# A change to a kernel

A Trainium2 kernel in Tile. Each change is traced through the code before it is run; then its result is given, and at the end why.

## The inputs

From the reference program:

~~~python
D_MODEL = 2048
BATCH = 1
SEQ = 512
DEPTH = 1
CHUNK = 64
Q_BLOCK = 128
EPS = 1e-6
SB_HEADS = 8
SB_HEAD_DIM = 128
SB_WIDTH = SB_HEADS * SB_HEAD_DIM
MLA_HEADS = 8
MLA_NOPE_DIM = 128
MLA_ROPE_DIM = 64
MLA_QK_DIM = MLA_NOPE_DIM + MLA_ROPE_DIM
MLA_V_DIM = 128
MLA_WIDTH = MLA_HEADS * MLA_V_DIM
Q_LORA_RANK = 512
KV_LORA_RANK = 256
ROPE_THETA = 10000.0
D_MIX = SB_WIDTH + MLA_WIDTH
IN_SPLITS = (SB_WIDTH, SB_WIDTH, SB_WIDTH, SB_WIDTH,
             Q_LORA_RANK, KV_LORA_RANK, MLA_ROPE_DIM, MLA_WIDTH)
D_IN = sum(IN_SPLITS)
kernel_name = 'hybrid_stickbreak_mla_block'
_drawn_inputs = setup_inputs
def setup_inputs(seed: int = 0) -> dict:
    key = jax.random.key(seed)
    ks = jax.random.split(key, 12)
    f32 = jnp.float32
    x = jax.random.normal(ks[0], (BATCH, SEQ, D_MODEL), f32)
    positions = jnp.broadcast_to(jnp.arange(SEQ, dtype=jnp.int32)[None, :], (BATCH, SEQ))
    pre_norm_w = 1.0 + 0.05 * jax.random.normal(ks[1], (DEPTH, D_MODEL), f32)
    w_in = jax.random.normal(ks[2], (DEPTH, D_MODEL, D_IN), f32) * D_MODEL ** -0.5
    q_norm_w = 1.0 + 0.05 * jax.random.normal(ks[3], (DEPTH, Q_LORA_RANK), f32)
    w_q_up = jax.random.normal(ks[4], (DEPTH, Q_LORA_RANK, MLA_HEADS * MLA_QK_DIM), f32) * Q_LORA_RANK ** -0.5
    kv_norm_w = 1.0 + 0.05 * jax.random.normal(ks[5], (DEPTH, KV_LORA_RANK), f32)
    w_kv_up = jax.random.normal(ks[6], (DEPTH, KV_LORA_RANK, MLA_HEADS * (MLA_NOPE_DIM + MLA_V_DIM)), f32) * KV_LORA_RANK ** -0.5
    w_out = jax.random.normal(ks[7], (DEPTH, D_MIX, D_MODEL), f32) * D_MIX ** -0.5
    post_norm_w = 1.0 + 0.05 * jax.random.normal(ks[8], (DEPTH, D_MODEL), f32)
    return {'x': x, 'positions': positions, 'pre_norm_w': pre_norm_w, 'w_in': w_in,
            'q_norm_w': q_norm_w, 'w_q_up': w_q_up, 'kv_norm_w': kv_norm_w, 'w_kv_up': w_kv_up,
            'w_out': w_out, 'post_norm_w': post_norm_w}
def setup_inputs(seed=0):
    import zlib
    import numpy as np
    out = dict(_drawn_inputs(seed))
    spreads = {}
    factors = {'q_norm_w': 8.0, 'kv_norm_w': 5.421}
    for name, (base, spread) in spreads.items():
        noise = np.random.default_rng([zlib.crc32(name.encode()), seed]).standard_normal(out[name].shape)
        drawn = base * np.exp(spread * noise) if base else spread * noise
        out[name] = __import__('jax').numpy.asarray(drawn.astype(out[name].dtype))
    for name, factor in factors.items():
        out[name] = (out[name] * factor).astype(out[name].dtype)
    return out
~~~

## The kernel

This version passes the check below.

~~~python
import math
from contextlib import ExitStack
import numpy as np
import concourse.bass as bass
import concourse.tile as tile
from concourse import mybir
from concourse._compat import with_exitstack
F32 = mybir.dt.float32
F32R = mybir.dt.float32r
BF16 = mybir.dt.bfloat16
I32 = mybir.dt.int32
AF = mybir.ActivationFunctionType
ALU = mybir.AluOpType
AX = mybir.AxisListType
PSUM = bass.MemoryType.PSUM
P = 128
S = 512
D = 2048
NK = D // P
NB = S // P
H = 8
EPS = 1e-6
NEG = -1.0e30
SB_SCALE = 1.0 / math.sqrt(128.0)
MLA_SCALE = 1.0 / math.sqrt(192.0)
MAGIC = 12582912.0
TWO_PI = 2.0 * math.pi
SIN_MAX = 3.1415925
SLOTS = {"g": 46, "q4": 4, "row": 6, "tr": 4, "t": 4, "gt": 2, "mv": 4, "qrt": 8}
N_RAW = 2
N_WARM = 10
N_HI = 3
def _bits(v, n):
    m, e = math.frexp(v)
    return math.ldexp(float(round(math.ldexp(m, n))), e - n)
def _parts(v, widths):
    out = []
    for n in widths:
        c = _bits(v, n)
        out.append(c)
        v -= c
    out.append(v)
    return out
@with_exitstack
def block(ctx: ExitStack, tc: tile.TileContext, a: dict):
    nc = tc.nc
    act, dve, pool, pe = nc.scalar, nc.vector, nc.gpsimd, nc.tensor
    const = ctx.enter_context(tc.tile_pool(name="const", bufs=1))
    gen = ctx.enter_context(tc.tile_pool(name="gen", bufs=1))
    dram = ctx.enter_context(tc.tile_pool(name="dram", bufs=1, space=bass.MemoryType.DRAM))
    ring = ctx.enter_context(tc.tile_pool(name="ring", bufs=N_RAW))
    tiny = ctx.enter_context(tc.tile_pool(name="tiny", bufs=16))
    psum = ctx.enter_context(tc.tile_pool(name="psum", bufs=4, space=PSUM))
    def g(name, dt=F32, tag="g"):
        return gen.tile([P, S], dt, tag=tag, name=name, bufs=SLOTS[tag])
    def bank(name, dt=F32):
        return psum.tile([P, S], dt, tag="ps", name=name, bufs=4)
    def zbank(name, dt=F32):
        return psum.tile([P, S], dt, tag="z", name=name, bufs=2)
    def tbank(name, dt=F32):
        return psum.tile([P, S], dt, tag="t", name=name, bufs=2)
    def sm(name):
        return g(name, tag="row")[:, :P]
    def tn(name, n=1):
        return tiny.tile([P, n], F32, tag="tiny", name=name)
    def load(out, in_):
        tc.keep_in_program_order(nc.sync.dma_start(out=out, in_=in_))
    def tokens(t, b):
        return t[:, b * P:(b + 1) * P]
    def split(hi, lo, src, scale=None, pin=False):
        if scale is None:
            i = act.copy(out=hi, in_=src)
            if pin:
                tc.keep_in_program_order(i)
            dve.tensor_tensor(out=lo, in0=src, in1=hi.bitcast(F32), op=ALU.subtract)
        else:
            act.activation(out=hi, in_=src, func=AF.Copy, scale=scale)
            dve.scalar_tensor_tensor(out=lo, in0=src, scalar=scale, in1=hi.bitcast(F32), op0=ALU.mult, op1=ALU.subtract)
    def weights(src, n):
        raw = ring.tile([P, 1024], F32, tag="raw", name="raw", bufs=N_RAW)
        load(out=raw[:, :n], in_=src)
        hi = ring.tile([P, 1024], F32R, tag="whi", name="whi", bufs=N_HI)
        lo = ring.tile([P, 1024], F32R, tag="wlo", name="wlo", bufs=N_HI)
        split(hi[:, :n], lo[:, :n], raw[:, :n])
        return hi, lo
    def small_weights(src, n, pin=False):
        raw = ring.tile([P, 768], F32, tag="mraw", name="mraw", bufs=1)
        pool.dma_start(out=raw[:, :n], in_=src)
        hi = ring.tile([P, 768], F32R, tag="mhi", name="mhi", bufs=1)
        lo = ring.tile([P, 768], F32R, tag="mlo", name="mlo", bufs=1)
        split(hi[:, :n], lo[:, :n], raw[:, :n], pin=pin)
        return hi, lo
    def mm(out, lhsT, rhs, start, stop, **kw):
        tc.keep_in_program_order(pe.matmul(out=out, lhsT=lhsT, rhs=rhs, start=start, stop=stop, **kw))
    def transpose(out, in_, identity):
        tc.keep_in_program_order(pe.transpose(out, in_, identity))
    def mm3(out, sth, stl, mvh, mvl, first, last, **kw):
        mm(out, sth, mvh, first, False, **kw)
        mm(out, sth, mvl, False, False, **kw)
        mm(out, stl, mvh, False, last, **kw)
    pre_w = const.tile([P, NK], F32, name="pre_w")
    nc.scalar.dma_start(out=pre_w, in_=a["pre_w"])
    mhalf = const.tile([P, NB], F32, name="mhalf")
    pool.memset(mhalf, -0.5)
    zero = const.tile([P, 1], F32, name="zero")
    pool.memset(zero, 0.0)
    warm = tn("warm")
    act.activation(out=warm, in_=zero, func=AF.Square)
    ones = const.tile([P, P], F32, name="ones")
    pool.memset(ones, 1.0)
    ident = const.tile([P, P], F32, name="ident")
    pool.affine_select(out=ident, in_=ones, compare_op=ALU.is_equal, fill=0.0, base=0, pattern=[[-1, P]], channel_multiplier=1)
    ident_r = const.tile([P, P], F32R, name="ident_r")
    zeros = sm("zeros")
    pool.memset(zeros, 0.0)
    m_sb = const.tile([P, P], F32, name="m_sb")
    pool.affine_select(out=m_sb, in_=zeros, compare_op=ALU.is_gt, fill=NEG, base=0, pattern=[[-1, P]], channel_multiplier=1)
    rstd_bc = const.tile([P, S], F32, name="rstd_bc")
    def rms_factor(name, ss, n, cols):
        m = tn(name + "_m", cols)
        dve.tensor_scalar(out=m, in0=ss, scalar1=1.0 / n, scalar2=EPS, op0=ALU.mult, op1=ALU.add)
        r = const.tile([P, cols], F32, name=name)
        pool.tensor_tensor(out=r, in0=m, in1=mhalf[:, :cols], op=ALU.pow)
        return r
    idle = g("idle", BF16)
    dve.memset(idle, 0.0)
    wb = zbank("warm_ps")
    for _ in range(N_WARM):
        mm(wb, idle[:, :P], idle, True, True)
    hh, hl = [], []
    ssx = const.tile([P, NB, 4], F32, name="ssx")
    x_pieces = [(b, i) for b in range(NB) for i in range(4)]
    def load_h(k, cuts=(slice(0, S),)):
        xk = g(f"xt{k}")
        hi, lo = g(f"hh{k}", F32R), g(f"hl{k}", F32R)
        hh.append(hi)
        hl.append(lo)
        for c in cuts:
            load(out=xk[:, c], in_=a["xt"][k][:, c])
            split(hi[:, c], lo[:, c], xk[:, c], scale=pre_w[:, k:k + 1])
            yield
    def square_x(n):
        for b, i in x_pieces[:n]:
            xx = g(f"xs{b}_{i}")
            load(out=xx, in_=a["x"][b * P:(b + 1) * P, i * S:(i + 1) * S])
            act.activation(out=xx, in_=xx, func=AF.Square, accum_out=ssx[:, b, i:i + 1])
        del x_pieces[:n]
    def group_proj(src, width, banks, first=False):
        cuts = [(0, 1), (1, 2)] if first else [(0, 2)]
        cuts += [(k, k + 2) for k in range(2, NK, 2)]
        for k0, k1 in cuts:
            parts = []
            if first:
                parts = [load_h(k, (slice(0, 256), slice(256, S)) if k == 0 else (slice(0, S),)) for k in range(k0, k1)]
                for p_ in parts:
                    next(p_)
            i, o = k0 // 2, (k0 % 2) * width
            wh, wl = weights(src[i, :, o:o + (k1 - k0) * width], (k1 - k0) * width)
            for p_ in parts:
                next(p_, None)
            for k in range(k0, k1):
                c = slice((k - k0) * width, (k - k0 + 1) * width)
                if first and k == 0:
                    for st, mv in ((hh, wh), (hl, wh), (hh, wl)):
                        for b in range(NB):
                            mm(banks[b][:, :width], tokens(st[k], b), mv[:, c], st is hh and mv is wh, False)
                    continue
                for b in range(NB):
                    mm3(banks[b][:, :width], tokens(hh[k], b), tokens(hl[k], b), wh[:, c], wl[:, c], k == 0, k == NK - 1)
                    yield
            if first and k0 >= 4:
                square_x(3)
    def column_proj(t, out):
        for half in range(2):
            wh, wl = weights(a["w_t"][t, half], 1024)
            for j in range(8):
                k = half * 8 + j
                c = slice(j * P, (j + 1) * P)
                mm3(out, wh[:, c], wl[:, c], hh[k], hl[k], k == 0, k == NK - 1)
                yield
    cq_banks = [zbank("cq") for _ in range(2)] + [tbank("cq") for _ in range(2)]
    for _ in group_proj(a["w_cq"], 512, cq_banks, first=True):
        pass
    pos_i = tiny.tile([P, NB], I32, tag="tinyi", name="pos_i", bufs=1)
    pool.dma_start(out=pos_i, in_=a["pos"])
    pos = tn("pos", NB)
    tc.keep_in_program_order(dve.tensor_copy(out=pos, in_=pos_i))
    freq = sm("freq")[:, :32]
    pool.dma_start(out=freq, in_=a["freq"])
    ang = sm("ang")
    for b in range(NB):
        tc.keep_in_program_order(dve.tensor_scalar(out=ang[:, b * 32:(b + 1) * 32], in0=freq, scalar1=pos[:, b:b + 1], scalar2=None, op0=ALU.mult))
    def rounded(src, scale, name):
        t = sm(name)
        dve.tensor_scalar(out=t, in0=src, scalar1=scale, scalar2=MAGIC, op0=ALU.mult, op1=ALU.add)
        dve.tensor_scalar(out=t, in0=t, scalar1=-MAGIC, scalar2=None, op0=ALU.add)
        return t
    def fma(out, x, c, y):
        dve.scalar_tensor_tensor(out=out, in0=x, scalar=c, in1=y, op0=ALU.mult, op1=ALU.add)
    def turns(n, unit, name):
        c1, c2, c3 = _parts(math.fmod(unit / TWO_PI, 1.0), (12, 12))
        t = sm(name)
        dve.tensor_scalar(out=t, in0=n, scalar1=c1, scalar2=None, op0=ALU.mult)
        w = rounded(t, 1.0, name + "w")
        dve.tensor_tensor(out=t, in0=t, in1=w, op=ALU.subtract)
        fma(t, n, c2, t)
        fma(t, n, c3, t)
        return t
    def reduced(r, name):
        w = rounded(r, 1.0 / TWO_PI, name)
        for p_ in _parts(TWO_PI, (12, 12)):
            fma(r, w, -p_, r)
    big = rounded(ang, 2.0 ** -20, "big")
    fma(ang, big, -2.0 ** 20, ang)
    f1 = turns(big, 2.0 ** 20, "f1")
    mid = rounded(ang, 2.0 ** -8, "mid")
    fma(ang, mid, -2.0 ** 8, ang)
    f2 = turns(mid, 2.0 ** 8, "f2")
    dve.tensor_tensor(out=f1, in0=f1, in1=f2, op=ALU.add)
    reduced(ang, "w1")
    fma(ang, f1, TWO_PI, ang)
    reduced(ang, "w2")
    dve.tensor_scalar(out=ang, in0=ang, scalar1=SIN_MAX, scalar2=-SIN_MAX, op0=ALU.min, op1=ALU.max)
    sin = sm("sin")
    tc.keep_in_program_order(act.activation(out=sin, in_=ang, func=AF.Sin))
    neg = sm("neg")
    dve.tensor_scalar(out=neg, in0=ang, scalar1=-1.0, scalar2=None, op0=ALU.mult)
    dve.tensor_tensor(out=ang, in0=ang, in1=neg, op=ALU.max)
    dve.tensor_scalar(out=ang, in0=ang, scalar1=-1.0, scalar2=math.pi / 2, op0=ALU.mult, op1=ALU.add)
    cos = sm("cos")
    act.activation(out=cos, in_=ang, func=AF.Sin)
    tabs = {}
    for nm, s in (("k", 1.0), ("q", MLA_SCALE)):
        ct = const.tile([P, NB, 2, 32], F32, name="cos_" + nm)
        st = const.tile([P, NB, 2, 32], F32, name="sin_" + nm)
        cv, sv = cos.rearrange("p (b f) -> p b f", b=NB), sin.rearrange("p (b f) -> p b f", b=NB)
        for half in range(2):
            dve.tensor_scalar(out=ct[:, :, half, :], in0=cv, scalar1=s, scalar2=None, op0=ALU.mult)
            dve.tensor_scalar(out=st[:, :, half, :], in0=sv, scalar1=s if half else -s, scalar2=None, op0=ALU.mult)
        tabs[nm] = (ct, st)
    ss = const.tile([P, NB], F32, name="ss")
    dve.tensor_reduce(out=ss, in_=ssx, axis=AX.X, op=ALU.add)
    rstd = rms_factor("rstd", ss, D, NB)
    rq_pos = const.tile([P, NB], F32, name="rq_pos")
    dve.tensor_scalar(out=rq_pos, in0=rstd, scalar1=SB_SCALE, scalar2=None, op0=ALU.mult)
    rq_neg = const.tile([P, NB], F32, name="rq_neg")
    dve.tensor_scalar(out=rq_neg, in0=rstd, scalar1=-SB_SCALE, scalar2=None, op0=ALU.mult)
    dve.tensor_copy(out=ident_r, in_=ident)
    q_w = const.tile([P, 4], F32, name="q_w")
    pool.dma_start(out=q_w, in_=a["q_w"])
    kv_w = const.tile([P, 2], F32, name="kv_w")
    pool.dma_start(out=kv_w, in_=a["kv_w"])
    def latent(banks, n, width, name):
        ssl = const.tile([P, NB], F32, name=name + "ss")
        cs = []
        for b in range(NB):
            c = g(f"{name}{b}")
            dve.tensor_scalar(out=c[:, :width], in0=banks[b][:, :width], scalar1=rstd[:, b:b + 1], scalar2=None, op0=ALU.mult)
            junk = g("junk", tag="tr")
            act.activation(out=junk[:, :n], in_=c[:, :n], func=AF.Square, accum_out=ssl[:, b:b + 1])
            cs.append(c)
        return cs, ssl
    def latent_scale(cs, r, n):
        for b in range(NB):
            dve.tensor_scalar(out=cs[b][:, :n], in0=cs[b][:, :n], scalar1=r[:, b:b + 1], scalar2=None, op0=ALU.mult)
    def latent_t(cs, c, new_bank, w, name):
        tp = new_bank("tpc")
        for b in range(NB):
            transpose(tokens(tp, b), cs[b][:, c * P:(c + 1) * P], ident)
        hi, lo = g(f"{name}h{c}", F32R), g(f"{name}l{c}", F32R)
        split(hi, lo, tp, scale=w[:, c:c + 1])
        return hi, lo
    done = {}
    def gate(t, name):
        ps = bank("gps")
        yield from column_proj(t, ps)
        gr = g(name, tag="gt")
        dve.tensor_tensor(out=gr, in0=ps, in1=rstd_bc, op=ALU.mult)
        sg = g("sg", tag="tr")
        act.activation(out=sg, in_=gr, func=AF.Sigmoid)
        dve.tensor_tensor(out=gr, in0=gr, in1=sg, op=ALU.mult)
        return gr
    def sb_values(grp):
        banks = [bank(f"v{grp}_{b}") for b in range(NB)]
        yield from group_proj(a["w_v"][grp], S, banks)
        out = []
        for b in range(NB):
            hi, lo = g(f"vh{grp}_{b}", F32R), g(f"vl{grp}_{b}", F32R)
            split(hi, lo, banks[b], scale=rstd[:, b:b + 1])
            out.append((hi, lo))
        return out
    def sb_queries(h):
        ps = bank("qp")
        yield from column_proj(h * 3, ps)
        qh, ql = g("qh", F32R, "q4"), g("ql", F32R, "q4")
        split(qh, ql, ps)
        return qh, ql
    def sb_keys(h):
        ps = bank("kp")
        yield from column_proj(h * 3 + 1, ps)
        kr = g("kr", tag="tr")
        dve.tensor_tensor(out=kr, in0=ps, in1=rstd_bc, op=ALU.mult)
        kh, kl = g("kh", F32R, "q4"), g("kl", F32R, "q4")
        split(kh, kl, kr)
        return kh, kl
    order = list(range(H, 2 * H)) + list(range(H))
    msplit = []
    last_mixed = {}
    def split_mixed():
        n = len(msplit)
        if n == 2 * H:
            return
        i = order[n]
        tag = "qrt" if n < 4 else "g"
        hi, lo = g(f"mxh{i}", F32R, tag), g(f"mxl{i}", F32R, tag)
        if i == H - 1:
            mx = last_mixed[0]
        else:
            mx = g("mx", tag="mv")
            pool.dma_start(out=mx, in_=mixed[i])
        split(hi, lo, mx)
        msplit.append((hi, lo))
    def out_mm(ps, b, c, wh, wl):
        mh, ml = msplit[c]
        mm3(ps, tokens(mh, b), tokens(ml, b), wh, wl, c == 0, c == 15)
    ssy = [const.tile([P, 5], F32, name=f"ssy{b}") for b in range(NB)]
    ypw = [[] for _ in range(NB)]
    y_tags = iter(["q4"] * 4 + ["row"] * 6 + ["gt"] * 2 + ["tr"] * 5)
    def out_piece(b, ps, pw):
        n = len(ypw[b])
        w = ps.shape[1]
        junk = zbank("junk")
        act.activation(out=junk[:, :w], in_=ps, func=AF.Square, scale=1.0 / math.sqrt(D), accum_out=ssy[b][:, n:n + 1])
        y = g(f"y{b}", tag=next(y_tags))[:, :w]
        dve.tensor_tensor(out=y, in0=ps, in1=pw, op=ALU.mult)
        ypw[b].append(y)
    def post_weight(gi):
        pw = g("pw", tag="tr")
        load(out=pw, in_=a["post_w"][0:1, gi * S:(gi + 1) * S].broadcast_to([P, S]))
        return pw
    w_tags = iter(["t"] * 4 + ["mv"] * 4 + ["g"] * 22)
    ws = []
    def resident_weights():
        raw = ring.tile([P, 1024], F32, tag="raw", name="raw", bufs=N_RAW)
        load(out=raw, in_=a["w_o"][3, len(ws) // 2])
        for j in range(2):
            hi, lo = g("woh", F32R, next(w_tags)), g("wol", F32R, next(w_tags))
            split(hi, lo, raw[:, j * S:(j + 1) * S])
            ws.append((hi, lo))
    def out_group(gi):
        banks = [bank(f"y{b}") for b in range(NB)]
        for i in range(8):
            wh, wl = weights(a["w_o"][gi, i], 1024)
            if i == 0:
                for _ in range(4):
                    split_mixed()
            if gi == 2 and i >= 3:
                resident_weights()
            for j in range(2):
                s_ = slice(j * S, (j + 1) * S)
                split_mixed()
                for b in range(NB):
                    out_mm(banks[b], b, i * 2 + j, wh[:, s_], wl[:, s_])
                    yield
        pw = post_weight(gi)
        for b in range(NB):
            out_piece(b, banks[b], pw)
    def filler():
        yield from group_proj(a["w_ckv"], 320, kv_banks)
        done["ckv",] = True
        for h in range(H):
            done["mgate", h] = yield from gate(24 + h, "mg")
        for h in range(H):
            if h % 4 == 0:
                done["v", h // 4] = yield from sb_values(h // 4)
            done["q", h] = yield from sb_queries(h)
            done["k", h] = yield from sb_keys(h)
            done["gate", h] = yield from gate(h * 3 + 2, "gt")
        for gi in range(3):
            yield from out_group(gi)
    steps = filler()
    taken = [0]
    def fill(n):
        for _ in range(n):
            next(steps, None)
        taken[0] += n
    def need(*key):
        while key not in done:
            fill(1)
        return done[key]
    def rotary_queries(grp, new_bank):
        ct, st = tabs["q"]
        shape = [P, 4, 2, 32]
        raw = ring.tile([P, 1024], F32, tag="raw", name="raw", bufs=N_RAW)
        load(out=raw, in_=a["w_qr"][grp])
        ws = []
        for i in range(2):
            tag = ("q4", "t")[grp]
            hi, lo = g("wqh", F32R, tag), g("wql", F32R, tag)
            split(hi, lo, raw[:, i * S:(i + 1) * S])
            ws.append((hi, lo))
        ps = [new_bank("qrp") for _ in range(2)]
        for c in range(4):
            if c == 0:
                fill(5)
            wh, wl = ws[c // 2]
            s_ = slice((c % 2) * 256, (c % 2 + 1) * 256)
            for b in range(NB):
                o = ps[b // 2][:, (b % 2) * 256:(b % 2 + 1) * 256]
                mm3(o, tokens(cq[c][0], b), tokens(cq[c][1], b), wh[:, s_], wl[:, s_], c == 0 and b % 2 == 0, c == 3 and b % 2 == 1,
                    skip_group_check=True)
        stacks = []
        for b in range(NB):
            x = ps[b // 2][:, (b % 2) * 256:(b % 2 + 1) * 256].rearrange("p (h s f) -> p h s f", h=4, s=2)
            uw = g("qru", tag="tr")
            u4, w4 = (uw[:, i * 256:(i + 1) * 256].rearrange("p (h s f) -> p h s f", h=4, s=2) for i in range(2))
            dve.tensor_tensor(out=u4, in0=x, in1=ct[:, b].unsqueeze(1).broadcast_to(shape), op=ALU.mult)
            dve.tensor_tensor(out=w4, in0=x[:, :, ::-1, :], in1=st[:, b].unsqueeze(1).broadcast_to(shape), op=ALU.mult)
            dve.tensor_tensor(out=uw[:, :256], in0=uw[:, :256], in1=uw[:, 256:], op=ALU.add)
            u3 = uw[:, :256].rearrange("p (h f) -> p h f", h=4)
            q2 = g("qst", F32R, "row")
            q4 = q2.rearrange("p (h s f) -> p h s f", h=4, s=2)
            split(q4[:, :, 0, :], q4[:, :, 1, :], u3)
            stacks.append(q2)
        return stacks
    def rotary_turn(stacks):
        out = []
        for h in range(4):
            tp = zbank("qtp", F32R)
            for b in range(NB):
                transpose(tokens(tp, b), tokens(stacks[b], h), ident_r)
            t = g("qrt", F32R, "qrt")
            act.copy(out=t, in_=tp.bitcast(F32))
            out.append(t)
            fill(2)
        return out
    cqs, ssq = latent(cq_banks, 512, 512, "cq")
    latent_scale(cqs, rms_factor("rcq", ssq, 512, NB), 512)
    kv_banks = [bank("ckv") for _ in range(NB)]
    fill(20)
    cq = []
    for c in range(4):
        cq.append(latent_t(cqs, c, tbank, q_w, "cqt"))
        fill(2)
    stacks = [rotary_queries(0, zbank), rotary_queries(1, tbank)]
    fill(2)
    qrs = rotary_turn(stacks[0])
    fill(4)
    qrs += rotary_turn(stacks[1])
    rb_ps = zbank("rb_ps")
    for b in range(NB):
        dg = sm("dg")
        dve.tensor_scalar(out=dg, in0=ident, scalar1=rstd[:, b:b + 1], scalar2=None, op0=ALU.mult)
        mm(tokens(rb_ps, b), ones, dg, True, True)
    act.copy(out=rstd_bc, in_=rb_ps)
    while ("ckv",) not in done:
        fill(1)
    ckvs, sskv = latent(kv_banks, 256, 320, "ckv")
    ct, st = tabs["k"]
    kst = []
    for b in range(NB):
        x = ckvs[b][:, 256:320].rearrange("p (s f) -> p s f", s=2)
        uw = g("kru", tag="tr")
        u, w = (uw[:, i * 64:(i + 1) * 64].rearrange("p (s f) -> p s f", s=2) for i in range(2))
        dve.tensor_tensor(out=u, in0=x, in1=ct[:, b], op=ALU.mult)
        dve.tensor_tensor(out=w, in0=x[:, ::-1, :], in1=st[:, b], op=ALU.mult)
        dve.tensor_tensor(out=u, in0=u, in1=w, op=ALU.add)
        ks = g("krs", F32R, "row")
        for i in range(2):
            split(ks[:, i * 64:(i + 1) * 64], ks[:, P + i * 64:P + (i + 1) * 64], uw[:, :64])
        kst.append(ks)
    latent_scale(ckvs, rms_factor("rckv", sskv, 256, NB), 256)
    def row_tiles(name):
        t0, t1, t2 = (g(name, tag="row") for _ in range(3))
        return [t0[:, 384:], t1[:, :256], t0[:, :384], t2]
    class Weighted:
        def __init__(self, rows, vals, c0):
            self.rows, self.vals, self.c0, self.av, self.t = rows, vals, c0, None, {}
        def turn(self, j):
            tp = tbank("tp")
            for b in range(j, NB):
                transpose(tokens(tp, b), self.rows[b][:, j * P:(j + 1) * P], ident)
            th, tl = g("th", F32R, "t"), g("tl", F32R, "t")
            if j == NB - 1:
                pool.memset(tokens(th, 2).bitcast(F32), 0.0)
                pool.memset(tokens(tl, 2).bitcast(F32), 0.0)
            split(th[:, j * P:], tl[:, j * P:], tp[:, j * P:])
            self.t[j] = th, tl
        def add(self, j):
            if j == 0:
                self.av = tbank("av")
            lo_col = min(j, 2) * P
            (th, tl), (vh, vl) = self.t.pop(j), self.vals[j]
            c = slice(self.c0, self.c0 + P)
            mm3(self.av[:, lo_col:], vh[:, c], vl[:, c], th[:, lo_col:], tl[:, lo_col:], j == 0, j == NB - 1)
        def finish(self, gt):
            out = g("mix", tag="tr")
            dve.tensor_tensor(out=out, in0=self.av, in1=gt, op=ALU.mult)
            return out
    def put_aside(i, t):
        pool.dma_start(out=mixed[i], in_=t)
    def mla_values(pair):
        wh, wl = small_weights(a["w_kvv"][pair], 512)
        out = []
        for b in range(NB):
            ps = zbank("mv")
            for c in range(2):
                s_ = slice(c * 256, (c + 1) * 256)
                mm3(ps[:, :256], tokens(ckv[c][0], b), tokens(ckv[c][1], b), wh[:, s_], wl[:, s_], c == 0, c == 1)
            v = g("mv", F32R, "mv")
            split(v[:, :256], v[:, 256:], ps[:, :256])
            out.append((v[:, :256], v[:, 256:]))
            fill(1)
        return out
    class Latent:
        def __init__(self, h):
            self.w = small_weights(a["w_head"][h], 768, pin=h == 0)
            self.qr = qrs[h]
        def queries(self):
            wh, wl = self.w
            ps = zbank("mqp")
            for c in range(4):
                s_ = slice(c * P, (c + 1) * P)
                mm3(ps, wh[:, s_], wl[:, s_], cq[c][0], cq[c][1], c == 0, c == 3)
            self.q = g("mqh", F32R, "q4"), g("mql", F32R, "q4")
            split(*self.q, ps, scale=MLA_SCALE)
        def keys(self):
            wh, wl = self.w
            ps = zbank("mkp")
            for c in range(2):
                s_ = slice(512 + c * P, 512 + (c + 1) * P)
                mm3(ps, wh[:, s_], wl[:, s_], ckv[c][0], ckv[c][1], c == 0, c == 1)
            self.k = g("mkh", F32R, "q4"), g("mkl", F32R, "q4")
            split(*self.k, ps)
            self.rows = row_tiles("p")
        def scores(self, b):
            (qh, ql), (kh, kl) = self.q, self.k
            n = (b + 1) * P
            w = max(n, 256)
            z = zbank("mz")
            mm3(z[:, :w], tokens(qh, b), tokens(ql, b), kh[:, :w], kl[:, :w], True, False)
            mm(z[:, :w], tokens(self.qr, b), krh[:, :w], False, False)
            mm(z[:, :w], tokens(self.qr, b), krl[:, :w], False, True)
            dve.memset(z[:64, n - 64:n], NEG)
            nm, sm_, ri = tn("nm"), tn("sm"), tn("ri")
            dve.tensor_reduce(out=nm, in_=z[:, :n], axis=AX.X, op=ALU.max, negate=True)
            p_ = self.rows[b]
            act.activation(out=p_, in_=z[:, :n], func=AF.Exp, bias=nm, accum_out=sm_)
            dve.reciprocal(out=ri, in_=sm_)
            dve.tensor_scalar(out=p_, in0=p_, scalar1=ri, scalar2=None, op0=ALU.mult)
    mixed = [dram.tile([P, S], F32, name=f"mixed{i}") for i in range(2 * H)]
    heads = {0: Latent(0)}
    fill(8)
    ktp = [zbank("ktp", F32R) for _ in range(2)]
    krt = []
    for i in range(2):
        for b in range(NB):
            transpose(tokens(ktp[i], b), tokens(kst[b], i), ident_r)
        t = g("krt", F32R)
        act.copy(out=t, in_=ktp[i].bitcast(F32))
        krt.append(t)
    krh, krl = krt
    ckv = []
    for c in range(2):
        fill(1)
        ckv.append(latent_t(ckvs, c, tbank, kv_w, "ckvt"))
    vals = {}
    for h in range(H + 1):
        cur = nxt = None
        if h < H:
            nxt = heads[h] if h in heads else heads.setdefault(h, Latent(h))
            nxt.queries()
        if h:
            cur = Weighted(heads[h - 1].rows, vals[(h - 1) // 2], ((h - 1) % 2) * P)
            cur.turn(0)
        if nxt:
            nxt.keys()
        else:
            fill(2)
        fill(2)
        if cur:
            cur.add(0)
            cur.turn(1)
        fill(2)
        if h == 0:
            fill(2)
        if nxt:
            nxt.scores(0)
            nxt.scores(1)
        else:
            fill(1)
        if cur:
            cur.add(1)
            cur.turn(2)
        fill(3)
        if nxt:
            nxt.scores(2)
        if cur:
            cur.add(2)
            cur.turn(3)
        fill(2)
        if nxt:
            nxt.scores(3)
        fill(1)
        if cur:
            cur.add(3)
            put_aside(H + h - 1, cur.finish(need("mgate", h - 1)))
        if h < H and h % 2 == 0:
            fill(2)
            vals[h // 2] = mla_values(h // 2)
            fill(2)
        fill(max(0, 4 * NK + NK * (h + 2) - taken[0]))
    for h in range(H):
        kh, kl = need("k", h)
        qh, ql = need("q", h)
        fill(4)
        rows = row_tiles("beta")
        for b in range(NB):
            n = (b + 1) * P
            w = max(n, 256)
            z = zbank("z")
            mm3(z[:, :w], tokens(qh, b), tokens(ql, b), kh[:, :w], kl[:, :w], True, True)
            dve.tensor_tensor(out=z[:, n - P:n], in0=z[:, n - P:n], in1=m_sb, op=ALU.add)
            keep, prod, beta = g("keep", tag="tr"), g("prod", tag="tr"), rows[b]
            act.activation(out=keep[:, :n], in_=z[:, :n], func=AF.Sigmoid, scale=rq_neg[:, b:b + 1])
            act.activation(out=beta, in_=z[:, :n], func=AF.Sigmoid, scale=rq_pos[:, b:b + 1])
            dve.tensor_tensor_scan(out=prod[:, :n][:, ::-1], data0=keep[:, :n][:, ::-1], data1=zero.broadcast_to([P, n]),
                                   initial=1.0, op0=ALU.mult, op1=ALU.add)
            dve.tensor_tensor(out=beta[:, :n - 1], in0=beta[:, :n - 1], in1=prod[:, 1:n], op=ALU.mult)
            fill((1, 3, 3, 7)[b])
        cur = Weighted(rows, need("v", h // 4), (h % 4) * P)
        for j in range(NB):
            cur.turn(j)
            fill(3)
            cur.add(j)
        out = cur.finish(need("gate", h))
        if h == H - 1:
            last_mixed[0] = out
        else:
            put_aside(h, out)
    for _ in steps:
        pass
    pw = post_weight(3)
    for i in range(5, 8):
        wh, wl = weights(a["w_o"][3, i], 1024)
        ws += [(wh[:, :S], wl[:, :S]), (wh[:, S:], wl[:, S:])]
    for b in range(NB):
        xs = []
        for i in range(2):
            if b % 2:
                xr = [g("xr"), g("xr")]
            else:
                xr = ring.tile([P, 1024], F32, tag="raw", name="xr", bufs=N_RAW)
                xr = [xr[:, :S], xr[:, S:]]
            for j in range(2):
                load(out=xr[j], in_=a["x"][b * P:(b + 1) * P, (2 * i + j) * S:(2 * i + j + 1) * S])
            xs += xr
        cuts = [slice(0, S)] if b < NB - 1 else [slice(0, 256), slice(256, S)]
        part = tn("part")
        for n, s_ in enumerate(cuts):
            ps = bank(f"y{b}")[:, :s_.stop - s_.start]
            for c in range(16):
                out_mm(ps, b, c, ws[c][0][:, s_], ws[c][1][:, s_])
            if n == len(cuts) - 1:
                dve.tensor_reduce(out=part, in_=ssy[b][:, :3 + n], axis=AX.X, op=ALU.add)
                dve.tensor_scalar(out=part, in0=part, scalar1=EPS, scalar2=None, op0=ALU.add)
            out_piece(b, ps, pw[:, s_])
        r2 = tn("r2")
        pool.tensor_tensor(out=r2, in0=ssy[b][:, 2 + len(cuts):3 + len(cuts)], in1=part, op=ALU.add)
        pool.tensor_tensor(out=r2, in0=r2, in1=mhalf[:, :1], op=ALU.pow)
        at = 0
        for i, y in enumerate(ypw[b]):
            w = y.shape[1]
            o = xs[at // S][:, at % S:at % S + w]
            if b == NB - 1 and i == 2:
                act.activation(out=y, in_=y, func=AF.Copy, scale=r2)
                pool.tensor_tensor(out=o, in0=y, in1=o, op=ALU.add)
            else:
                dve.scalar_tensor_tensor(out=o, in0=y, scalar=r2, in1=o, op0=ALU.mult, op1=ALU.add)
            (nc.sync, nc.scalar)[i % 2].dma_start(out=a["out"][b * P:(b + 1) * P, at:at + w], in_=o)
            at += w
def _layout(x, positions, pre_norm_w, w_in, q_norm_w, w_q_up, kv_norm_w, w_kv_up, w_out, post_norm_w):
    def c(v):
        return np.ascontiguousarray(v)
    x, pos = np.asarray(x)[0], np.asarray(positions)[0]
    w = np.asarray(w_in)[0].reshape(NK, P, -1)
    wq, wkv = np.asarray(w_q_up)[0].reshape(4, P, H, 192), np.asarray(w_kv_up)[0].reshape(2, P, H, 256)
    cols = []
    for h in range(H):
        cols += [h * P, 1024 + h * P, 3072 + h * P]
    cols += [4928 + h * P for h in range(H)]
    w_t = np.stack([w[:, :, o:o + P].reshape(2, 8, P, P).transpose(0, 2, 1, 3).reshape(2, P, 1024) for o in cols])
    def grouped(o, n):
        return w[:, :, o:o + n].reshape(8, 2, P, n).transpose(0, 2, 1, 3).reshape(8, P, 2 * n)
    w_head = np.concatenate([
        wq[..., :128].transpose(2, 1, 0, 3).reshape(H, P, 512),
        wkv[..., :128].transpose(2, 1, 0, 3).reshape(H, P, 256),
    ], axis=2)
    return {
        "xt": c(x.T.reshape(NK, P, S)),
        "x": c(x),
        "pos": c(pos.reshape(NB, P).T),
        "pre_w": c(np.asarray(pre_norm_w)[0].reshape(NK, P).T),
        "q_w": c(np.asarray(q_norm_w)[0].reshape(4, P).T),
        "kv_w": c(np.asarray(kv_norm_w)[0].reshape(2, P).T),
        "post_w": c(np.asarray(post_norm_w)),
        "w_t": c(w_t),
        "w_v": c(np.stack([grouped(2048, 512), grouped(2560, 512)])),
        "w_cq": c(grouped(4096, 512)),
        "w_ckv": c(grouped(4608, 320)),
        "w_qr": c(wq[..., 128:].reshape(4, P, 2, 256).transpose(2, 1, 0, 3).reshape(2, P, 1024)),
        "w_head": c(w_head),
        "w_kvv": c(wkv[..., 128:].reshape(2, P, 4, 256).transpose(2, 1, 0, 3).reshape(4, P, 512)),
        "w_o": c(np.roll(np.asarray(w_out)[0], 1024, axis=0).reshape(8, 2, P, 4, 512).transpose(3, 0, 2, 1, 4).reshape(4, 8, P, 1024)),
        "freq": c(np.broadcast_to(np.float32(10000.0) ** (-np.arange(0, 64, 2, dtype=np.float32) / np.float32(64)), (P, 32))),
    }
def kernel(**inputs):
    import concourse.bacc as bacc
    from concourse.bass_utils import run_bass_kernel_spmd
    arrays = _layout(**inputs)
    nc = bacc.Bacc("TRN2", target_bir_lowering=False, num_devices=1)
    aps = {n: nc.dram_tensor("in_" + n, v.shape, mybir.dt.from_np(v.dtype), kind="ExternalInput").ap() for n, v in arrays.items()}
    aps["out"] = nc.dram_tensor("out_0", (S, D), F32, kind="ExternalOutput").ap()
    with tile.TileContext(nc) as tc:
        block(tc, aps)
    r = run_bass_kernel_spmd(nc, [{"in_" + n: v for n, v in arrays.items()}], core_ids=[0])
    return r.results[0]["out_0"].reshape(1, S, D)
~~~

## The check

Each version is built for the chip and then run in the instruction-level simulator with its race detector on. The run must end, and the outputs must be finite and agree with the reference within bounds. A version can fail by a data race, a semaphore race, a deadlock, NaN or inf, wrong values, a read of memory that it has not written, or a refusal by the build. The simulator fills memory that was never written with NaN and refuses most reads of bytes that still belong to an earlier tile. Tile gives a tile its slot at its first write; tiles of one tag take their slots in the order in which the code first writes them, while other ready work may be reordered; a deadlock over slots is found when the kernel is built. The race detector takes semaphore waits and drains, with what follows from them, as order. Queue order serves between TensorE's matmuls and transposes, except in the row-tile case below; on another engine it does not order a compute instruction's write after an earlier compute instruction's read, whatever the distance. It also counts as data races, when nothing orders them, two engines on one PSUM bank and 32-partition quadrant, reads included; two matmuls from different row tiles of one tiling mode into one bank and quadrant; and two Pool instructions in which different Q7 cores both read or both write the same 16 partitions, the cores being counted from each operand's start partition. A wait on an engine's compute instruction covers its earlier compute instructions. Most reads of SBUF or PSUM bytes last written under another tensor's name are refused, padding included.

## Change 1, to the kernel above

~~~diff
--- before.py
+++ after.py
@@ -26,8 +26,8 @@
 MAGIC = 12582912.0
 TWO_PI = 2.0 * math.pi
 SIN_MAX = 3.1415925
-SLOTS = {"g": 46, "q4": 4, "row": 6, "tr": 4, "t": 4, "gt": 2, "mv": 4, "qrt": 8}
-N_RAW = 2
+SLOTS = {"g": 48, "q4": 4, "row": 6, "tr": 4, "t": 4, "gt": 2, "mv": 4, "qrt": 8}
+N_RAW = 4
 N_WARM = 10
 N_HI = 3
 def _bits(v, n):
@@ -324,29 +324,30 @@
         mh, ml = msplit[c]
         mm3(ps, tokens(mh, b), tokens(ml, b), wh, wl, c == 0, c == 15)
     ssy = [const.tile([P, 5], F32, name=f"ssy{b}") for b in range(NB)]
-    ypw = [[] for _ in range(NB)]
-    y_tags = iter(["q4"] * 4 + ["row"] * 6 + ["gt"] * 2 + ["tr"] * 5)
-    def out_piece(b, ps, pw):
-        n = len(ypw[b])
+    ypw = [{} for _ in range(NB)]
+    y_tags = iter(["q4"] * 4 + ["row"] * 6 + ["gt"] * 2 + ["tr"] * 4 + ["g"])
+    def square_sum(b, ps, junk):
+        n = pieces[b]
+        pieces[b] += 1
+        act.activation(out=junk, in_=ps, func=AF.Square, scale=1.0 / math.sqrt(D), accum_out=ssy[b][:, n:n + 1])
+    pieces = [0] * NB
+    def out_piece(b, at, ps, pw, junk=None):
         w = ps.shape[1]
-        junk = zbank("junk")
-        act.activation(out=junk[:, :w], in_=ps, func=AF.Square, scale=1.0 / math.sqrt(D), accum_out=ssy[b][:, n:n + 1])
+        square_sum(b, ps, (zbank("junk") if junk is None else junk)[:, :w])
         y = g(f"y{b}", tag=next(y_tags))[:, :w]
         dve.tensor_tensor(out=y, in0=ps, in1=pw, op=ALU.mult)
-        ypw[b].append(y)
-    def post_weight(gi):
-        pw = g("pw", tag="tr")
+        ypw[b][at] = y
+    def sum_piece(b, at, ps, u, pw, junk):
+        w = ps.shape[1]
+        y = g(f"y{b}", tag=next(y_tags))[:, :w]
+        dve.tensor_tensor(out=y, in0=ps, in1=u, op=ALU.add)
+        square_sum(b, y, junk[:, :w])
+        dve.tensor_tensor(out=y, in0=y, in1=pw, op=ALU.mult)
+        ypw[b][at] = y
+    def post_weight(gi, tag="tr"):
+        pw = g("pw", tag=tag)
         load(out=pw, in_=a["post_w"][0:1, gi * S:(gi + 1) * S].broadcast_to([P, S]))
         return pw
-    w_tags = iter(["t"] * 4 + ["mv"] * 4 + ["g"] * 22)
-    ws = []
-    def resident_weights():
-        raw = ring.tile([P, 1024], F32, tag="raw", name="raw", bufs=N_RAW)
-        load(out=raw, in_=a["w_o"][3, len(ws) // 2])
-        for j in range(2):
-            hi, lo = g("woh", F32R, next(w_tags)), g("wol", F32R, next(w_tags))
-            split(hi, lo, raw[:, j * S:(j + 1) * S])
-            ws.append((hi, lo))
     def out_group(gi):
         banks = [bank(f"y{b}") for b in range(NB)]
         for i in range(8):
@@ -354,17 +355,138 @@
             if i == 0:
                 for _ in range(4):
                     split_mixed()
-            if gi == 2 and i >= 3:
-                resident_weights()
+            if 4 <= 8 * gi + i < 12:
+                first_sums(8 * gi + i - 4)
             for j in range(2):
                 s_ = slice(j * S, (j + 1) * S)
                 split_mixed()
                 for b in range(NB):
                     out_mm(banks[b], b, i * 2 + j, wh[:, s_], wl[:, s_])
                     yield
+            if gi == 1 and i >= 4:
+                last_sum(2 * i - 8)
+                last_sum(2 * i - 7)
         pw = post_weight(gi)
         for b in range(NB):
-            out_piece(b, banks[b], pw)
+            out_piece(b, gi * S, banks[b], pw)
+    HALF = S // 2
+    sums = {}
+    w_sums = [dram.tile([4, P, 1024], F32, name=f"w_sums{n}") for n in range(4)]
+    def weight_sums(j):
+        i, c = j // 2, slice((j % 2) * S, (j % 2 + 1) * S)
+        b11, b12, b22, b21 = (g("wsum", tag="qrt") for _ in range(4))
+        for t, gi, k in ((b11, 2, 0), (b12, 3, 0), (b22, 3, 4), (b21, 2, 4)):
+            pool.dma_start(out=t, in_=a["w_o"][gi, k + i][:, c])
+        for n, (out, x, y) in enumerate(((b11, b12, b11), (b12, b22, b12), (b22, b22, b11), (b21, b21, b22))):
+            dve.tensor_tensor(out=out, in0=x, in1=y, op=ALU.subtract)
+            pool.dma_start(out=w_sums[n][i][:, c], in_=out)
+    def mixed_again(n):
+        t = g("mx", tag="mv")
+        pool.dma_start(out=t, in_=mixed[order[n]])
+        return t
+    def first_sums(j):
+        x, y = mixed_again(j), mixed_again(j + 8)
+        t, s4 = g("st", tag="tr"), g("st4", tag="tr")[:, :HALF]
+        s1, s2 = t[:, :HALF], t[:, HALF:]
+        dve.tensor_tensor(out=s1, in0=x[:, HALF:], in1=y[:, HALF:], op=ALU.add)
+        dve.tensor_tensor(out=s2, in0=s1, in1=x[:, :HALF], op=ALU.subtract)
+        dve.tensor_tensor(out=s4, in0=y[:, :HALF], in1=s2, op=ALU.subtract)
+        h12, l12, hl4 = g("s12h", F32R), g("s12l", F32R), g("s4", F32R)
+        split(h12, l12, t)
+        split(hl4[:, :HALF], hl4[:, HALF:], s4)
+        sums[j] = h12, l12, hl4
+    def last_sum(j):
+        x = mixed_again(j)
+        s3 = x[:, HALF:]
+        dve.tensor_tensor(out=s3, in0=x[:, :HALF], in1=s3, op=ALU.subtract)
+        split(msplit[j][0][:, HALF:], msplit[j][1][:, HALF:], s3)
+    def factor(which, j, r):
+        lo_, hi_ = slice(r * P, (r + 1) * P), slice(HALF + r * P, HALF + (r + 1) * P)
+        if which in ("S1", "S2"):
+            c = lo_ if which == "S1" else hi_
+            return sums[j][0][:, c], sums[j][1][:, c]
+        if which == "S4":
+            return sums[j][2][:, lo_], sums[j][2][:, hi_]
+        k, c = {"A11": (0, lo_), "S3": (0, hi_), "A12": (8, lo_), "A22": (8, hi_)}[which]
+        return msplit[j + k][0][:, c], msplit[j + k][1][:, c]
+    def product(banks, which, srcs, start, stop):
+        for i in range(4):
+            wh, wl = weights(srcs[i], 1024)
+            for j in (2 * i, 2 * i + 1):
+                s_ = slice((j % 2) * S, (j % 2 + 1) * S)
+                for r in range(2):
+                    mm3(banks[r], *factor(which, j, r), wh[:, s_], wl[:, s_], start and j == 0, stop and j == 7)
+                    yield
+    def last_columns():
+        w11, w21, w22 = ([a["w_o"][gi, k + i] for i in range(4)] for gi, k in ((2, 0), (2, 4), (3, 4)))
+        x = [bank("sx") for _ in range(2)]
+        yield from product(x, "A11", w11, True, False)
+        s1 = [g("s1", tag="t") for _ in range(2)]
+        s15 = [g("s15", tag="t") for _ in range(2)]
+        for r in range(2):
+            act.copy(out=s1[r], in_=x[r])
+        z = [zbank("sz") for _ in range(2)]
+        yield from product(z, "S1", w_sums[0], True, True)
+        for r in range(2):
+            dve.tensor_tensor(out=s15[r], in0=z[r], in1=s1[r], op=ALU.add)
+        y = [tbank("sy") for _ in range(2)]
+        yield from product(y, "S2", w_sums[2], True, True)
+        for r in range(2):
+            dve.tensor_tensor(out=s1[r], in0=y[r], in1=s1[r], op=ALU.add)
+            dve.tensor_tensor(out=s15[r], in0=y[r], in1=s15[r], op=ALU.add)
+        pw2, pw3 = post_weight(2, "mv"), post_weight(3, "mv")
+        junk = g("junk", tag="mv")
+        v = [bank("sv") for _ in range(2)]
+        yield from product(v, "S3", w_sums[1], True, False)
+        for r in range(2):
+            sum_piece(2 + r, 3 * S, v[r], s15[r], pw3, junk)
+        yield from product(v, "A22", w_sums[3], False, True)
+        for r in range(2):
+            sum_piece(2 + r, 2 * S, v[r], s1[r], pw2, junk)
+        kept = []
+        for i in range(4):
+            raw = ring.tile([P, 1024], F32, tag="raw", name="raw", bufs=N_RAW)
+            load(out=raw, in_=w22[i])
+            for j in range(2):
+                hi, lo = g("woh", F32R, ("g", "qrt")[j]), g("wol", F32R, ("g", "qrt")[j])
+                split(hi, lo, raw[:, j * S:(j + 1) * S])
+                kept.append((hi, lo))
+        yield from product(x, "A12", w21, False, True)
+        for r in range(2):
+            out_piece(r, 2 * S, x[r], pw2, junk)
+        for b in (2, 3):
+            residual(b)
+        for b in (0, 1):
+            cuts = [slice(0, S)] if b == 0 else [slice(0, 256), slice(256, S)]
+            for s_ in cuts:
+                ps = zbank("sp")[:, :s_.stop - s_.start]
+                for j in range(8):
+                    mm3(ps, *factor("S4", j, b), kept[j][0][:, s_], kept[j][1][:, s_], j == 0, j == 7)
+                    yield
+                sum_piece(b, 3 * S + s_.start, ps, s15[b][:, s_], pw3[:, s_], junk)
+            residual(b, b == 1)
+    def residual(b, tail=False):
+        xs = []
+        for i in range(4):
+            xr = g("xr")
+            load(out=xr, in_=a["x"][b * P:(b + 1) * P, i * S:(i + 1) * S])
+            xs.append(xr)
+        n = pieces[b]
+        part = tn("part")
+        dve.tensor_reduce(out=part, in_=ssy[b][:, :n - 1], axis=AX.X, op=ALU.add)
+        dve.tensor_scalar(out=part, in0=part, scalar1=EPS, scalar2=None, op0=ALU.add)
+        r2 = tn("r2")
+        pool.tensor_tensor(out=r2, in0=ssy[b][:, n - 1:n], in1=part, op=ALU.add)
+        pool.tensor_tensor(out=r2, in0=r2, in1=mhalf[:, :1], op=ALU.pow)
+        for i, (at, y) in enumerate(sorted(ypw[b].items())):
+            w = y.shape[1]
+            o = xs[at // S][:, at % S:at % S + w]
+            if tail and i == 2:
+                act.activation(out=y, in_=y, func=AF.Copy, scale=r2)
+                pool.tensor_tensor(out=o, in0=y, in1=o, op=ALU.add)
+            else:
+                dve.scalar_tensor_tensor(out=o, in0=y, scalar=r2, in1=o, op0=ALU.mult, op1=ALU.add)
+            (nc.sync, nc.scalar)[i % 2].dma_start(out=a["out"][b * P:(b + 1) * P, at:at + w], in_=o)
     def filler():
         yield from group_proj(a["w_ckv"], 320, kv_banks)
         done["ckv",] = True
@@ -376,8 +498,9 @@
             done["q", h] = yield from sb_queries(h)
             done["k", h] = yield from sb_keys(h)
             done["gate", h] = yield from gate(h * 3 + 2, "gt")
-        for gi in range(3):
+        for gi in range(2):
             yield from out_group(gi)
+        yield from last_columns()
     steps = filler()
     taken = [0]
     def fill(n):
@@ -628,6 +751,7 @@
                                    initial=1.0, op0=ALU.mult, op1=ALU.add)
             dve.tensor_tensor(out=beta[:, :n - 1], in0=beta[:, :n - 1], in1=prod[:, 1:n], op=ALU.mult)
             fill((1, 3, 3, 7)[b])
+        weight_sums(h)
         cur = Weighted(rows, need("v", h // 4), (h % 4) * P)
         for j in range(NB):
             cur.turn(j)
@@ -636,49 +760,9 @@
         out = cur.finish(need("gate", h))
         if h == H - 1:
             last_mixed[0] = out
-        else:
-            put_aside(h, out)
+        put_aside(h, out)
     for _ in steps:
         pass
-    pw = post_weight(3)
-    for i in range(5, 8):
-        wh, wl = weights(a["w_o"][3, i], 1024)
-        ws += [(wh[:, :S], wl[:, :S]), (wh[:, S:], wl[:, S:])]
-    for b in range(NB):
-        xs = []
-        for i in range(2):
-            if b % 2:
-                xr = [g("xr"), g("xr")]
-            else:
-                xr = ring.tile([P, 1024], F32, tag="raw", name="xr", bufs=N_RAW)
-                xr = [xr[:, :S], xr[:, S:]]
-            for j in range(2):
-                load(out=xr[j], in_=a["x"][b * P:(b + 1) * P, (2 * i + j) * S:(2 * i + j + 1) * S])
-            xs += xr
-        cuts = [slice(0, S)] if b < NB - 1 else [slice(0, 256), slice(256, S)]
-        part = tn("part")
-        for n, s_ in enumerate(cuts):
-            ps = bank(f"y{b}")[:, :s_.stop - s_.start]
-            for c in range(16):
-                out_mm(ps, b, c, ws[c][0][:, s_], ws[c][1][:, s_])
-            if n == len(cuts) - 1:
-                dve.tensor_reduce(out=part, in_=ssy[b][:, :3 + n], axis=AX.X, op=ALU.add)
-                dve.tensor_scalar(out=part, in0=part, scalar1=EPS, scalar2=None, op0=ALU.add)
-            out_piece(b, ps, pw[:, s_])
-        r2 = tn("r2")
-        pool.tensor_tensor(out=r2, in0=ssy[b][:, 2 + len(cuts):3 + len(cuts)], in1=part, op=ALU.add)
-        pool.tensor_tensor(out=r2, in0=r2, in1=mhalf[:, :1], op=ALU.pow)
-        at = 0
-        for i, y in enumerate(ypw[b]):
-            w = y.shape[1]
-            o = xs[at // S][:, at % S:at % S + w]
-            if b == NB - 1 and i == 2:
-                act.activation(out=y, in_=y, func=AF.Copy, scale=r2)
-                pool.tensor_tensor(out=o, in0=y, in1=o, op=ALU.add)
-            else:
-                dve.scalar_tensor_tensor(out=o, in0=y, scalar=r2, in1=o, op0=ALU.mult, op1=ALU.add)
-            (nc.sync, nc.scalar)[i % 2].dma_start(out=a["out"][b * P:(b + 1) * P, at:at + w], in_=o)
-            at += w
 def _layout(x, positions, pre_norm_w, w_in, q_norm_w, w_q_up, kv_norm_w, w_kv_up, w_out, post_norm_w):
     def c(v):
         return np.ascontiguousarray(v)
@@ -718,7 +802,7 @@
     import concourse.bacc as bacc
     from concourse.bass_utils import run_bass_kernel_spmd
     arrays = _layout(**inputs)
-    nc = bacc.Bacc("TRN2", target_bir_lowering=False, num_devices=1)
+    nc = bacc.Bacc("TRN2", target_bir_lowering=False, num_devices=1, dynamic_dma_scratch_size=4096)
     aps = {n: nc.dram_tensor("in_" + n, v.shape, mybir.dt.from_np(v.dtype), kind="ExternalInput").ap() for n, v in arrays.items()}
     aps["out"] = nc.dram_tensor("out_0", (S, D), F32, kind="ExternalOutput").ap()
     with tile.TileContext(nc) as tc:
~~~

### Trace

1. The hunks, in order.
- `SLOTS` "g" goes 46 to 48 and `N_RAW` 2 to 4, in tags `g` and `raw`.
- `ypw` becomes dicts. `square_sum`, `out_piece` and `sum_piece` use `ssy`, zbank junk and `y_tags`. `resident_weights` goes.
- `out_group` gains `first_sums` (tags `mv`, `tr`, `g`) and `last_sum` (tag `mv`, right halves of `msplit`).
- New: `w_sums` in DRAM, `weight_sums` (tag `qrt`), `mixed_again` (tag `mv`), `factor`, `product`, `last_columns` (PSUM tags ps, z, t) and `residual`.
- `filler` runs two `out_group`s, then `last_columns`.
- `weight_sums(h)` enters the stick-breaking head loop after the `b` loop.
- `put_aside` now runs for h = 7 as well, and the old tail goes.
- `dynamic_dma_scratch_size=4096`.

2. Space. Is the growth paid for? `g` adds 2 x 2048 = 4096 bytes and `raw` adds 2 x 4096 = 8192, together 12288 per partition.
- The Trainium skill's SBUF page gives 224 KiB with a 16 KiB descriptor carveout, so a 4096-byte scratch frees 12288.
- In total, `gen` is 80 tiles x 2048 = 163840. `ring` is 16384 + 12288 + 12288 + 9216 = 50176.
- `const` has five tiles of note (ones, ident, ident_r, m_sb at 512 each, rstd_bc at 2048), four tables of 1024, and under 1 KiB of small ones, so about 9 KiB. `tiny` is about 0.5 KiB.
- The sum is near 223700 against 229376 - 4096 = 225280, with the same slack as before. Closed by the matching 12288.

3. Algebra. Does the seven-product scheme give the last 1024 columns?
- `weight_sums`: b11 becomes B12-B11 = T1, b12 becomes B22-B12 = T3, b22 becomes B22-T1 = T2, and b21 becomes B21-T2 = -T4. The in-place order is right, since T2 reads b11 after T1.
- `first_sums`: s1 = A21+A22, s2 = s1-A11, s4 = A12-s2. `last_sum`: A11-A21.
- x = A11·B11. s15 = P1+P5, then s1 = P1+P6 and s15 = P1+P5+P6.
- v = S3·T3, and v+s15 is C22. Adding A22·(-T4) to v and then s1 gives C21. x plus A12·B21 is C11. S4·B22+s15 is C12.
- The identity holds.

4. `last_sum` overwrites A21. Is it still needed? At gi = 1 it runs after i = 4 for c = 0, 1, up to i = 7 for c = 6, 7. `out_mm` used c = 0..7 at i = 0..3, and gi = 1 is the last plain group. Closed.

5. `y_tags`. Two groups give 8 pieces, C22 and C21 give 4, C11 gives 2, and C12 gives 1 + 2: 17 in all. The iterator has 4 + 6 + 2 + 4 + 1 = 17. `ssy` needs at most 5 columns. Closed.

6. Tag `tr` against the last mix. `last_mixed[0]` holds a `tr` slot until `split_mixed` n = 15, at gi = 0, i = 5, j = 1. `first_sums(0)` and `first_sums(1)` take four `tr` tiles before that. Does the fourth wait on the mix?
- Slots come from a free pool. In this kernel `xt` tiles share `g` with long-lived `hh` and `hl`, which strict rotation could not serve.
- So the fourth tile takes the slot of the first `t`, released after its split and the subtractions. Three slots circulate. Closed.

7. Tag `g` in `out_group`. `msplit` n = 4..15 takes 24 tiles and `sums` takes 8 x 3 = 24, exactly 48. `hh`, `hl`, `vh` and `vl` have had their last readers by the end of head 7. Closed.

8. Tag `qrt`, 8 slots, has two kinds of tenant. `weight_sums(h)` writes four `wsum` tiles per head. `split_mixed` writes, by `tag = "qrt" if n < 4 else "g"`, the eight tiles of `msplit[0..3]`. Does `weight_sums(7)` come before or after those eight in the code's order? This depends on where the generator stands.

9. Generator position at h = 7.
- The yields before `out_group` are 64 (ckv) + 128 (gates) + 2 x 64 (values) + 8 x 48 = 704. `done["k", 7]` is set as the generator passes yield 688, and that same `next` stops at yield 689, the first of gate 7's sixteen.
- `need("k", h)` returns with the generator at 689 or later. Then `fill(4)` and `fill((1, 3, 3, 7)[b])` over b add 4 + 14 = 18 steps, reaching 707.
- Gate 7 ends at 704. Step 705 sets `done["gate", 7]` and enters `out_group(0)`.
- It takes `weights(a["w_o"][0, 0], 1024)`, then four `split_mixed` calls at `i == 0`, then a fifth at j = 0. The first four read `mixed[8..11]`, already put aside.
- If the generator were ahead at `need`, the entry would be earlier still.

10. So all eight `qrt` tiles of `msplit[0..3]` are first written, in code order, before `weight_sums(7)`, which stands after the `b` loop. For an early head, say h = 0, `need` stops at 289 and the fills reach 307, far from `out_group`, so `weight_sums(0)` to `weight_sums(6)` only compete with each other and with released `qrs`.

11. Can `weight_sums(7)` ever get a slot? Its first write is `pool.dma_start(out=t, in_=a["w_o"][gi, k + i][:, c])` into `b11`. All 8 slots belong to `msplit[0..3]`, none of which can be released before its last reader.
- Those readers are `out_mm` in both groups, `last_sum(0..3)`, and, in `last_columns`, `factor("A11")` and `factor("S3")`, both through `msplit[j + k]` with k = 0.
- The S3 product, `product(v, "S3", w_sums[1], True, False)`, is the last.

12. What must precede the S3 product? `mm` uses `keep_in_program_order`, so `product(z, "S1", w_sums[0], True, True)` comes first on TensorE. Its i = 3 chunk is `weights(w_sums[0][3], 1024)`, all 1024 columns.
- Columns 512 to 1023 of that block come only from `weight_sums(7)` (j = 7, i = 3, second half). The read of DRAM therefore depends on that head's store, which depends on `b11`'s subtraction, which depends on `b11` having a slot.

13. The cycle closes: `wsum` of head 7 waits for release of an `msplit[0..3]` tile; that release waits for the S3 matmuls; those follow the S1 matmuls; those wait for `w_sums[0][3]`; that waits for `wsum` of head 7. Could reordering put `wsum(7)` first? Tiles of one tag are first written in code order, so no. Only after S3 could a slot come free.

14. Remaining places, briefly. VectorE reads at most one PSUM operand in `ps + u` and `z + s1`. No new Pool instruction touches PSUM. Each `w_sums[n]` block is written by two heads before its read in program order. `x` is read by `act.copy` with its accumulation open, and the Trainium skill's PSUM page allows a synchronised read mid-group. None of these would fail sooner at build time.

15. Weighing. The arithmetic, space, `tr`, `g` and `y_tags` counts close. The `qrt` cycle does not, and it holds on every schedule, because it rests on 18 fills against 16 gate steps and on code-order first writes. The forecast is that the build reports a deadlock over the `qrt` slots.

Verdict before the run: it deadlocks (chance of passing: 4 in 100).

### Result

The version deadlocked.

~~~text
DeadlockException: Deadlock detected!
Tile wsum_6073 (needed by I-6077, InstDMACopy from kernel.py::379) is waiting for a slot of tag 'qrt' of pool 'gen' (bufs=8); all of that tag's slots are held by mxh10_6046, mxh11_6052, mxh8_6034, mxh9_6040, mxl10_6047, mxl11_6053, mxl8_6035, mxl9_6041.
If the tiles on a line above must be live at the same time, raise bufs= for their tag or give some of them another tag.
  line 808, in kernel: with tile.TileContext(nc) as tc:
~~~

## Trying a fix

Steps 10 to 13 found this fault. `wsum_6073` is the first tile of `weight_sums(7)`, and its copy I-6077 waits on `qrt`, whose 8 slots `mxh8_6034` to `mxl11_6053` hold. The head's sums must come earlier in code order than `out_group(0)`.

~~~diff
--- before.py
+++ after.py
@@ -738,4 +738,5 @@
         qh, ql = need("q", h)
         fill(4)
+        weight_sums(h)
         rows = row_tiles("beta")
         for b in range(NB):
@@ -752,5 +753,4 @@
             dve.tensor_tensor(out=beta[:, :n - 1], in0=beta[:, :n - 1], in1=prod[:, 1:n], op=ALU.mult)
             fill((1, 3, 3, 7)[b])
-        weight_sums(h)
         cur = Weighted(rows, need("v", h // 4), (h % 4) * P)
         for j in range(NB):
~~~

At head 7 the call now stands at step 693, twelve before the entry at 705. The four `wsum` tiles take slots first and free them after their stores, so `msplit[0..3]` follows. The later `kept` tiles need 8 `qrt` slots, free after S3. Space is unchanged. The remaining risk is a fault hidden so far: the reads of `x` and `v` inside an open accumulation, or the smaller DMA scratch. Chance of passing: 84 in 100.

The patched version stopped with an error in the simulator.

~~~text
RuntimeError: Attempt to read from psum tensor sx_6874 but that data is in the middle of an accumulation group. 
~~~

### A second try, on top of the first

The first fault is gone: the build passed, and a fault that the deadlock hid now shows. `sx_6874` is a bank of `x`. `product(x, "A11", w11, True, False)` starts its group and never sets `stop`, since A12 was to close it. `act.copy(out=s1[r], in_=x[r])` reads it in between, and the check refuses that, although step 14 took it as allowed. The same slip stands at `v`: S3 leaves the group open, and `sum_piece` and its `v + s15` read it before A22. The repair tried here closes each group before its read and still gives C21 and C11 both products. Keeping P1 in `s1` and P1 + P6 in a new `s16`, to which S3 is added on VectorE, lets all four products be whole groups. Resuming a stopped group instead would rest on the simulator's group check.

~~~diff
--- before.py
+++ after.py
@@ -421,5 +421,5 @@
         w11, w21, w22 = ([a["w_o"][gi, k + i] for i in range(4)] for gi, k in ((2, 0), (2, 4), (3, 4)))
         x = [bank("sx") for _ in range(2)]
-        yield from product(x, "A11", w11, True, False)
+        yield from product(x, "A11", w11, True, True)
         s1 = [g("s1", tag="t") for _ in range(2)]
         s15 = [g("s15", tag="t") for _ in range(2)]
@@ -432,16 +432,18 @@
         y = [tbank("sy") for _ in range(2)]
         yield from product(y, "S2", w_sums[2], True, True)
+        s16 = [g("s16") for _ in range(2)]
         for r in range(2):
-            dve.tensor_tensor(out=s1[r], in0=y[r], in1=s1[r], op=ALU.add)
+            dve.tensor_tensor(out=s16[r], in0=y[r], in1=s1[r], op=ALU.add)
             dve.tensor_tensor(out=s15[r], in0=y[r], in1=s15[r], op=ALU.add)
         pw2, pw3 = post_weight(2, "mv"), post_weight(3, "mv")
         junk = g("junk", tag="mv")
         v = [bank("sv") for _ in range(2)]
-        yield from product(v, "S3", w_sums[1], True, False)
+        yield from product(v, "S3", w_sums[1], True, True)
         for r in range(2):
             sum_piece(2 + r, 3 * S, v[r], s15[r], pw3, junk)
-        yield from product(v, "A22", w_sums[3], False, True)
+            dve.tensor_tensor(out=s16[r], in0=v[r], in1=s16[r], op=ALU.add)
+        yield from product(v, "A22", w_sums[3], True, True)
         for r in range(2):
-            sum_piece(2 + r, 2 * S, v[r], s1[r], pw2, junk)
+            sum_piece(2 + r, 2 * S, v[r], s16[r], pw2, junk)
         kept = []
         for i in range(4):
@@ -452,7 +454,7 @@
                 split(hi, lo, raw[:, j * S:(j + 1) * S])
                 kept.append((hi, lo))
-        yield from product(x, "A12", w21, False, True)
+        yield from product(x, "A12", w21, True, True)
         for r in range(2):
-            out_piece(r, 2 * S, x[r], pw2, junk)
+            sum_piece(r, 2 * S, x[r], s1[r], pw2, junk)
         for b in (2, 3):
             residual(b)
~~~

No group is open at any read now, and each sum takes one PSUM operand. C21 is A22's product plus S3, P1 and P6, and C11 is A12's product plus P1. The two `s16` tiles come after S2, whose end frees 16 `g` slots, so no cycle arises; `y_tags` still gives 17. The risk left is a hidden fault further on, in the tail's slots or in values. Chance of passing: 85 in 100.

The patched version passed the check.

The pass confirms both causes for the check: the reordered `weight_sums(h)` and the closed groups. The patched version was not run on a chip. The first patch cures the deadlock: the slot cycle is gone. The second leaves no group open at a read, which the check asks for here and the hardware does not. It gives up adding A11 to A12 and S3 to A22 inside PSUM, at the price of four more VectorE adds and two `s16` tiles in `g`. The first try's run shows that the open read of `x` was refused; whether the hunks for `v` were needed was not tested apart.

## Why change 1 failed

The deciding rule is the check's own: tiles of one tag are first written in code order, so a later tenant cannot overtake holders whose last reader waits for its data. Before the change the last weight group took its tiles from `t`, `mv`, `g` and, for its last three blocks, `whi` and `wlo` of `ring`, and no tile of `qrt` was written after `msplit[0..3]`.

The second fault has another rule. The simulator can refuse a read of PSUM data in the middle of an accumulation group, between a matmul with `start` and the one with `stop`. The Trainium skill's PSUM page says that hardware allows a synchronised read there, so this refusal is the checker's, and the patch cures that fault for the check. The kernel before the change evacuated each bank after its group had stopped.

On a chip. The build stops while the instructions are being ordered, so no program exists and nothing reaches a chip.

The trace in hindsight. Steps 9 to 13 decided it. The recounts hold: 704 yields, position 689 + 18 = 707, head 0 from 289 to 307, 80 `gen` tiles, 17 `y_tags`.

Step 8 is false in "has two kinds of tenant": `qrt` also serves `rotary_turn`'s tiles and, in `last_columns`, `woh`/`wol`, so there are four. The slot argument is unaffected.

The pass of the patched version bears out the space, `y_tags`, `tr` and `g` counts of steps 2, 5, 6 and 7 for the simulator, with two `s16` tiles passing through `g` besides. It also bears out the identity of step 3, with two of its sums moved to VectorE. Step 14's mid-group read holds for the hardware, but the first try's run shows that the simulator refuses it. Its remark that nothing there would fail sooner than the deadlock stands: that fault showed only once the build had passed.

To carry over. When a change gives a full tag to a second group of tiles, find by step count where a generator first writes its own long-lived tiles of that tag, and check whether the newcomer's data is needed before those tiles' last reader. Then check that each PSUM read comes after its group's `stop`, since the simulator can refuse what the hardware allows.
